# A change to a kernel

A Trainium2 kernel in raw Bass. Each change is traced through the code before it is run; then its result is given, and at the end why.

## The inputs

From the reference program:

~~~python
D_MODEL = 1024
BATCH = 1
SEQ = 512
DEPTH = 2
N_MIXERS = 3
GRID_W = 64
EPS = 1e-6
N_HEADS = 16
HEAD_DIM = D_MODEL // N_HEADS
N_KV_HEADS = 4
Q_BLOCK = 128
ROPE_THETA = 10000.0
HY_ORDER = 2
HY_EMB_DIM = 33
HY_FILTER_WIDTH = 64
HY_FAST_DECAY = 0.3
HY_SLOW_DECAY = 1.5
HY_TARGET = 1e-2
S5_GROUP = 16
S5_GROUPS = D_MODEL // S5_GROUP
S5_STATE = 64
S5_DT_MIN = 1e-3
S5_DT_MAX = 1e-1
D_FF = 2816
DEPTH_2 = 1
HEAD_DIM_2 = 64
N_HEADS_SWA = D_MODEL // (2 * HEAD_DIM_2)
N_KV_SWA = max(1, N_HEADS_SWA // 4)
N_HEADS_FOX = D_MODEL // (2 * HEAD_DIM_2)
WINDOW = 128
BLOCK = 128
D_FF_2 = ((8 * D_MODEL // 3 + 127) // 128) * 128
CONV_WIDTH = 3
NEG = -1e30
Q_A = N_HEADS_SWA * HEAD_DIM_2
KV_A = N_KV_SWA * HEAD_DIM_2
Q_B = N_HEADS_FOX * HEAD_DIM_2
F_B = N_HEADS_FOX
D_IN = Q_A + 2 * KV_A + 3 * Q_B + F_B
D_MIX = Q_A + Q_B
_drawn_inputs = setup_inputs
def setup_inputs(seed=0):
    out = dict(first_inputs(seed))
    for name, value in second_inputs(seed + 1).items():
        if name != "x":
            out[name + "_2"] = value
    return out
def setup_inputs(seed=0):
    import zlib
    import numpy as np
    out = dict(_drawn_inputs(seed))
    spreads = {}
    factors = {'norm1_g': 4.119,
     'norm2_g': 6.176,
     'final_g': 2.676,
     'attn_q_gain': 8.0,
     'attn_k_gain': 8.0,
     'hy_conv_b': 4.703,
     'hy_f_b1': 4.968,
     'hy_f_b2': 3.024,
     'hy_f_freq': 8.0,
     'ffn_conv_b': 8.0,
     'g_attn_2': 6.253,
     'sinks_2': 198.89,
     'g_mlp_2': 3.548,
     'conv_b_2': 8.0}
    for name, (base, spread) in spreads.items():
        noise = np.random.default_rng([zlib.crc32(name.encode()), seed]).standard_normal(out[name].shape)
        drawn = base * np.exp(spread * noise) if base else spread * noise
        out[name] = __import__('jax').numpy.asarray(drawn.astype(out[name].dtype))
    for name, factor in factors.items():
        out[name] = (out[name] * factor).astype(out[name].dtype)
    return out
~~~

## The kernel

This version passes the check below. Parts that the changes do not touch are left out, as marked.

~~~python
import math
import concourse.bass as bass
import numpy as np
from concourse import mybir
from concourse.alu_op_type import AluOpType as ALU
F32 = mybir.dt.float32
F32R = mybir.dt.float32r
ACT = mybir.ActivationFunctionType
AX = mybir.AxisListType
P = 128
L = 512
D = 1024
KT = D // P
LT = L // P
# ... lines 15 to 28 left out
ORDERS = 2
EMB = 33
FW = 64
# ... lines 32 to 51 left out
VECTOR_ROWS = _at
PT_TILES = -(-VECTOR_ROWS // P)
# ... lines 54 to 98 left out
def build_program(nc, A, C, out):
    CONST0 = 16512
    X0 = CONST0 + 8192
    HH0 = X0 + KT * L * 4
    HL0 = HH0 + KT * L * 4
    UNIT = 2 * KT * P
    RAW0 = HL0 + KT * L * 4
    HI0 = RAW0 + 2 * UNIT * 4
    LO0 = HI0 + 2 * UNIT * 4
    AREA = LO0 + 2 * UNIT * 4
# ... lines 109 to 111 left out
    def at(name, offset, shape, dt=F32):
        return nc.alloc_sbuf_tensor_at(name, shape, dt, offset=offset)
    def sizeof(shape):
        return 4 * int(np.prod(shape[1:]))
    def region(start, *wanted):
        made = []
        for name, shape, dt in wanted:
            made.append(at(name, start, shape, dt))
            start += (sizeof(shape) + 31) // 32 * 32
            assert start <= TOP, name
        return made
    (ident, ones, eps_col, vec, mod, gsc, silu_c, head_mean, swap_m, gain_cols, fcols, rms_cols, rstd_cols,
     mxs, nmx, sums, recs, es, bf_col, sink_b, nrm_cols) = region(
        CONST0,
        ("ident", [P, P], F32), ("ones_col", [P, 2], F32), ("eps_col", [P, 1], F32),
        ("vec", [P, VECTOR_ROWS], F32), ("mod", [P, 3, 6 * KT], F32), ("gsc", [P, 3, 2, KT], F32),
        ("silu_c", [P, 2, KT], F32), ("head_mean", [P, 2], F32), ("swap_m", [P, P], F32),
        ("gain_cols", [P, 2], F32), ("fcols", [FW, 3], F32), ("rms_cols", [P, 2, 8], F32),
# ... lines 130 to 132 left out
    x = at("x_res", X0, [P, KT, L])
    hh = at("h_hi", HH0, [P, KT, L], F32R)
    hl = at("h_lo", HL0, [P, KT, L], F32R)
    raw = [at(f"w_raw{i}", RAW0 + i * UNIT * 4, [P, UNIT]) for i in range(2)]
    whi = [at(f"w_hi{i}", HI0 + i * UNIT * 4, [P, UNIT], F32R) for i in range(2)]
    wlo = [at(f"w_lo{i}", LO0 + i * UNIT * 4, [P, UNIT], F32R) for i in range(2)]
    ada_raw = [at(f"ada_raw{i}", ADA0 + i * TRIPLE * 4, [P, TRIPLE]) for i in range(2)]
# ... lines 140 to 154 stand in the diff
        ("dif_h", [P, LT, 512], F32R), ("dif_l", [P, LT, 512], F32R))
    assert AREA + 65536 <= ADA0
    arg, turns = region(AREA + 32768, ("sin_arg", [FW, L], F32), ("sin_turns", [FW, L], F32))
    x_rows = at("x_rows", HH0, [P, LT, D])
    NORM0 = AREA + 57344
    nsq, nt1, nacc = region(NORM0, ("norm_sq", [P, 2, 512], F32), ("norm_t", [P, 2, 512], F32),
                            ("norm_sum", [P, 512], F32))
    assert NORM0 + 10240 <= ADA0
    qh, kh, vh, rope, qsq, qf, qt = region(
        AREA, ("q_heads", [HD, HEADS, L], F32), ("k_heads", [HD, KV_HEADS, L], F32),
        ("v_rows", [P, LT, KV_HEADS * HD], F32), ("rope_sb", [P, 2, L], F32),
        ("q_sq", [P, 2, 512], F32), ("q_f", [P, 2, 512], F32), ("q_t", [P, 2, 512], F32))
    rx, = region(AREA + 61440, ("head_factors", [P, 2, 512], F32))
    assert AREA + 65536 <= ADA0
    probs1, = region(AREA + 45056, ("probs1", [P, 2, 512], F32))
    probsT1, = region(AREA + 49152, ("probsT1", [P, 2, LT, 512], F32))
    hid_h, hid_l, fc, fs, fh = region(
        AREA, ("hid_h", [P, FH, L], F32R), ("hid_l", [P, FH, L], F32R), ("conv_g", [P, 2, L], F32),
        ("silu_g", [P, 2, L], F32), ("hid_f", [P, 2, L], F32))
    fv, = region(AREA + 69632, ("conv_v", [P, 2, L], F32))
# ... lines 175 to 198 left out
    raw_done, hi_done, used = sem("raw_done"), sem("hi_done"), sem("units_used")
    ada_in = [sem("ada_in0"), sem("ada_in1")]
    ada_st, ada_mm, ada_ev = sem("ada_steps"), sem("ada_columns"), sem("ada_mods")
    prep = sems("prep", "small vecs consts x trans cols silu")
    sn = sems("sin", "pe chain act")
    fl = sems("filt", "in fb fbused fa as_ pm nmm nrec nbt nrow phi plo mhi mlo sp ev st")
    xs = sems("xload", "in pe ev")
    def load(sp, r, it, parts):
        if r >= 2:
            sp.wait_ge(raw_done, r - 1 + 2 * it)
        for dst, src in parts(raw[r % 2]):
            sp.dma_start(dst, src).then_inc(raw_in[r % 2], 16)
    def split_hi(act, r, s, it, n):
        act.wait_ge(raw_in[r % 2], 32 * (r // 2 + 1) + 32 * it)
        if s >= 2:
            act.wait_ge(used, s - 1 + 2 * it)
        nc.scalar.activation(whi[s % 2][:, :n], raw[r % 2][:, :n], ACT.Copy).then_inc(hi_done, 1)
    def split_lo(dve, r, s, it, n):
        dve.wait_ge(hi_done, s + 1 + 2 * it)
        nc.vector.tensor_tensor(wlo[s % 2][:, :n], raw[r % 2][:, :n], whi[s % 2][:, :n].bitcast(F32),
                                ALU.subtract).then_inc(raw_done, 1)
    def three_pass(out_ap, lhs, rhs, first, last, check=True):
# ... lines 221 to 234 left out
    def split_ahead(eng, split, n_units, r0, s0, n_el, nxt, body, take=2):
# ... lines 236 to 243 left out
    ring = {}
# ... lines 245 to 252 left out
        ring[name] = (r_at, s_at, n_el, units)
        r_at += units
        s_at += units if weights else 0
    def cols2(w, c0, it_step, it, c1=None):
        src = w.rearrange("(k p) n -> p k n", p=P)
# ... lines 258 to 266 left out
        src = w[half * FH * P:(half + 1) * FH * P, :].rearrange("(k p) n -> p k n", p=P)
# ... lines 268 to 281 left out
    def tile_of(t, i, it, step, sl=slice(None)):
# ... lines 283 to 305 left out
    def ada_step(dve, T, c, it):
        dve.wait_ge(ada_in[c % 2], 16 * (4 * T + c // 2 + 1) + 16 * it)
        dve.wait_ge(ada_st, 9 * T + 1 + c + 2 * it)
        which = T // 4
        s = silu_c[:, which, c:c + 1] if isinstance(it, int) else silu_c[:, which, bass.ds(c + 2 * it, 1)]
        nc.vector.scalar_tensor_tensor(ada_acc[:], ada_raw[c % 2][:], s, ada_acc[:], ALU.mult, ALU.add)\
          .then_inc(ada_st, 1)
    def ada_columns(pe, T):
        pe.wait_ge(ada_st, 9 * T + 9)
        for i in range(3 * KT):
            last = nc.tensor.matmul(bank[6][:, i:i + 1], ada_acc[:, i * P:(i + 1) * P], ones[:, 0:1], start=True, stop=True)
        last.then_inc(ada_mm, 1)
    def ada_mods(dve, T):
# ... lines 319 to 324 left out
        nc.vector.tensor_tensor(m, bank[6][:, 0:3 * KT], vec[:, bias:bias + 3 * KT], ALU.add).then_inc(ada_ev, 1)
        dve.wait_ge(ada_ev, 2 * T + 1)
        nc.vector.scalar_tensor_tensor(gsc[:, b, h, :], m[:, KT:2 * KT], 1.0, vec[:, gain:gain + KT],
                                       ALU.add, ALU.mult).then_inc(ada_ev, 1)
    vec_pieces = []
    for name, n in VECTORS:
# ... lines 331 to 335 left out
        while done < n:
            g = COL[name] + done
            take = min(n - done, P - g % P)
            vec_pieces.append((vec_raw[g % P:g % P + take, g // P, :], rows[done:done + take, :]))
# ... lines 340 to 343 left out
    SMALL = [(ident[:], C["identity"]), (head_mean[:], C["head_mean"]), (swap_m[:], C["swap"]),
# ... lines 345 to 348 left out
    FIRST = [(zt[:], C["pos_t"]), (fw1[:], A["hy_f_w1"][0]), (fw2[:], A["hy_f_w2"][0]),
             (fcols[:, 0:1], column("hy_f_b1")), (fcols[:, 1:2], column("hy_f_b2")), (fcols[:, 2:3], column("hy_f_freq"))]
    FILT = [(fw3[:], A["hy_f_w3"][0]), (decay[:], C["decay"].rearrange("(t p) d -> p t d", p=P))]
    def table_parts(table, part):
        src = C[table][part].rearrange("(t p) k -> p t k", p=P)
        def parts(slot):
            v = slot[:].rearrange("p (t k) -> p t k", t=LT)
# ... lines 356 to 384 stand in the diff
        nc.scalar.activation(silu_c[:].rearrange("p a k -> p (a k)"), vec[:, COL["c"]:COL["c"] + 2 * KT], ACT.Silu)\
          .then_inc(prep["silu"], 1)
    def sin_pe(pe):
        pe.wait_ge(prep["small"], 16 * len(FIRST))
        nc.tensor.matmul(bank[0][0:FW, :], fw1[:], zt[:], start=True, stop=True).then_inc(sn["pe"], 1)
        pe.wait_ge(sn["act"], 1)
        nc.tensor.matmul(bank[1][0:FW, :], fw2[:], a1[:], start=True, stop=True).then_inc(sn["pe"], 1)
    def sin_dve(dve):
        n = 0
        for i in range(2):
            dve.wait_ge(sn["pe"], i + 1)
            for step in range(6):
                if n:
                    dve.wait_ge(sn["chain"], n)
                if step == 0:
                    if i:
                        dve.wait_ge(sn["act"], i)
                    ins = nc.vector.tensor_scalar(arg[:], bank[i][0:FW, :], fcols[:, i:i + 1], fcols[:, 2:3], ALU.add, ALU.mult)
                elif step == 1:
                    ins = nc.vector.tensor_scalar(turns[:], arg[:], 1.0 / TWO_PI, ROUND, ALU.mult, ALU.add)
# ... lines 405 to 414 left out
    def sin_act(act):
        for i, dst in enumerate((a1, a2)):
            act.wait_ge(sn["chain"], 6 * (i + 1))
            nc.scalar.activation(dst[:], arg[:], ACT.Sin).then_inc(sn["act"], 1)
    fl_st = [sem("filt_stored0"), sem("filt_stored1")]
    GROUPS = 2 * ORDERS
    tab_done = sem("tk_tables")
    def tables_act(act, name, hi):
        r0 = ring[name][0]
        for part in range(2):
            act.wait_ge(raw_in[(r0 + part) % 2], 32 * ((r0 + part) // 2 + 1))
            nc.scalar.activation(hi[:, part], raw[(r0 + part) % 2][:].rearrange("p (t k) -> p t k", t=LT), ACT.Copy)\
              .then_inc(tab_done, 1)
    def tables_dve(dve, name, hi, lo, before):
        r0 = ring[name][0]
        for part in range(2):
            dve.wait_ge(tab_done, before + part + 1)
            nc.vector.tensor_tensor(lo[:, part], raw[(r0 + part) % 2][:].rearrange("p (t k) -> p t k", t=LT),
                                    hi[:, part].bitcast(F32), ALU.subtract).then_inc(raw_done, 1)
    def filt_mm(pe, n):
# ... lines 435 to 441 left out
        ins.then_inc(fl["fb"], 1)
    def norm_mm(pe, n):
        pe.wait_ge(fl["fa"], n + 1)
        if n >= LT and n % LT == 0:
            pe.wait_ge(fl["nrec"], 2 * (n // LT))
        for b in range(4):
            ins = nc.tensor.matmul(bank[7][:, b:b + 1], asum[:, n % 2, b * P:(b + 1) * P], ones[:, 0:1],
                                   start=(n % LT == 0 and b == 0), stop=(n % LT == LT - 1), skip_group_check=True)
        ins.then_inc(fl["nmm"], 1)
    def norm_row_mm(pe, g):
# ... lines 452 to 454 left out
        for b in range(4):
            ins = nc.tensor.transpose(bank[6][:, b * P:(b + 1) * P], nrm_cols[:, b:b + 1].broadcast_to([P, P]), ident[:])
        ins.then_inc(fl["nbt"], 1)
    def spectra_mm(pe, g, part, k):
        e = 8 * g + 4 * part + k
        if e >= 2:
            pe.wait_ge(fl["ev"], e - 1)
        src = ((sum_h, sum_l), (dif_h, dif_l))[part]
        for t in range(LT):
            if k == 0:
                pe.wait_ge(fl["mlo" if part else "plo"], LT * g + t + 1)
            ks = slice(k * P, (k + 1) * P)
            ins = three_pass(bank[4 + e % 2][:], (tk_h[:, part, t, ks], tk_l[:, part, t, ks]),
                             (src[0][:, t], src[1][:, t]), t == 0, t == LT - 1)
        ins.then_inc(fl["sp"], 1)
    def filter_pe(pe):
        pe.wait_ge(sn["act"], 2)
# ... lines 472 to 489 stand in the diff
        def fb(n):
            g, t = divmod(n, LT)
            dve.wait_ge(fl["fb"], n + 1)
            if n >= 2:
                dve.wait_ge(fl["pm"], n - 1)
                dve.wait_ge(fl["as_"], n - 1)
            dec = decay[:, t, (g % 2) * 512:(g % 2) * 512 + 512]
            nc.vector.tensor_tensor(fwd[:, n % 2], bank[2 * (n % 2)][:], dec, ALU.mult)
            ins = nc.vector.tensor_tensor(bwd[:, n % 2], bank[2 * (n % 2) + 1][:], dec, ALU.mult)
            if t == 0:
                ins.then_inc(step, 1)
                chain[0] += 1
                dve.wait_ge(step, chain[0])
                ins = nc.vector.memset(bwd[0:1, n % 2, :], 0.0)
            ins.then_inc(fl["fbused"], 1)
        def asum_(n):
            dve.wait_ge(fl["as_"], n + 1)
            if n >= 2:
                dve.wait_ge(fl["nmm"], n - 1)
            nc.vector.tensor_tensor(asum[:, n % 2], afwd[:], abwd[:], ALU.add).then_inc(fl["fa"], 1)
        def lo(n, part):
            dve.wait_ge(fl["mhi" if part else "phi"], n + 1)
            src, h, l_ = ((sum_f, sum_h, sum_l), (dif_f, dif_h, dif_l))[part]
            nc.vector.tensor_tensor(l_[:, n % LT], src[:, n % LT], h[:, n % LT].bitcast(F32), ALU.subtract)\
              .then_inc(fl["mlo" if part else "plo"], 1)
# ... lines 515 to 519 left out
        def ev(g, part, k):
            e = 8 * g + 4 * part + k
            dve.wait_ge(fl["sp"], e + 1)
            dve.wait_ge(fl["nrow"], g + 1)
            if e >= 2:
                dve.wait_ge(fl_st[e % 2], 16 * (e // 2))
            nc.vector.tensor_tensor(spec_out[:, e % 2], bank[4 + e % 2][:], rn_row[:], ALU.mult).then_inc(fl["ev"], 1)
        dve.wait_ge(fl["in"], 32)
        for n in range(LT):
# ... lines 529 to 538 stand in the diff
            m = LT * (g + 1)
            more = g + 1 < GROUPS
# ... lines 541 to 572 stand in the diff
            if n:
                act.wait_ge(fl["fa"], n)
            nc.scalar.activation(afwd[:], fwd[:, n % 2], ACT.Abs)
            nc.scalar.activation(abwd[:], bwd[:, n % 2], ACT.Abs).then_inc(fl["as_"], 1)
        def hi(n, part):
            act.wait_ge(fl["pm"], n + 1)
            if n >= LT:
# ... lines 580 to 589 stand in the diff
            act.wait_ge(fl["nbt"], g + 1)
            if g:
                act.wait_ge(fl["ev"], 8 * g)
            nc.scalar.activation(rn_row[:], bank[6][:], ACT.Copy).then_inc(fl["nrow"], 1)
            if g + 1 < GROUPS:
                for t in range(LT):
# ... lines 596 to 598 left out
    def filter_pool(pool):
        for n in range(GROUPS * LT):
# ... lines 601 to 605 left out
            nc.gpsimd.tensor_tensor(sum_f[:, t], fwd[:, n % 2], bwd[:, n % 2], ALU.add)
            nc.gpsimd.tensor_tensor(dif_f[:, t], fwd[:, n % 2], bwd[:, n % 2], ALU.subtract).then_inc(fl["pm"], 1)
# ... lines 608 to 610 left out
    def filter_sp(sp):
        for e in range(8 * GROUPS):
            g, part, k = e // 8, e // 4 % 2, e % 4
            o, dh = divmod(g, 2)
            sp.wait_ge(fl["ev"], e + 1)
            sp.dma_start(spectra[o, 2 * dh:2 * dh + 2, :, k, part, :].rearrange("q p c -> p q c"),
                         spec_out[:, e % 2].rearrange("p (q c) -> p q c", q=2)).then_inc(fl_st[e % 2], 16)
    def xload_sp(sp):
        sp.wait_ge(fl["fbused"], GROUPS * LT)
        sp.dma_start(x_rows[:], A["x"][0].rearrange("(t p) d -> p t d", p=P)).then_inc(xs["in"], 16)
    def xload_pe(pe):
        pe.wait_ge(xs["in"], 16)
        for k in range(KT):
            if k >= 4:
                pe.wait_ge(xs["ev"], k - 3)
# ... lines 626 to 637 stand in the diff
    class Norm:
        def __init__(self, ready, scale, shift, mods, nxt=None):
            self.s = norm_sems
            self.late = (ring[nxt][0] + 1, ring[nxt][1] + 1, ring[nxt][2]) if nxt else None
            self.ready, self.scale, self.shift, self.mods = ready, scale, shift, mods
            self.a, self.b, self.m = KT * norm_count["norms"], norm_count["norms"], KT * norm_count["modulated"]
# ... lines 644 to 656 stand in the diff
              .then_inc(s["rt"], 1)
            if self.late:
                r, su, n_el = self.late
                split_hi(act, r, su, 0, n_el)
            if self.shift is not None:
# ... lines 662 to 676 stand in the diff
                nc.gpsimd.tensor_tensor(wlo[su % 2][:, :n_el], raw[r % 2][:, :n_el], whi[su % 2][:, :n_el].bitcast(F32),
                                        ALU.subtract).then_inc(raw_done, 1)
        def pe(self, pe):
            s = self.s
            pe.wait_ge(s["ac"], ADDS * (self.b + 1))
            for t, src in enumerate((nacc, nsq[:, 0], nsq[:, 1])):
                if t:
                    pe.wait_ge(s["sq"], self.a + KT - 2 + t)
                for b in range(LT):
                    ins = nc.tensor.matmul(bank[7][:, b:b + 1], src[:, b * P:(b + 1) * P], ones[:, 0:1],
                                           start=(t == 0 and b == 0), stop=(t == 2), skip_group_check=True)
            ins.then_inc(s["st"], 1)
            pe.wait_ge(s["rc"], self.b + 1)
            for b in range(LT):
                ins = nc.tensor.transpose(bank[6][:, b * P:(b + 1) * P], rstd_cols[:, 0, b:b + 1].broadcast_to([P, P]), ident[:])
            ins.then_inc(s["bc"], 1)
        def dve(self, dve):
# ... lines 694 to 699 left out
            dve.wait_ge(self.ready[0], self.ready[1] + KT)
            for t in range(KT + 1):
# ... lines 702 to 711 left out
                if t >= 1:
                    dve.wait_ge(s["hi"], self.m + t)
                    nc.vector.scalar_tensor_tensor(hl[:, t - 1], nt1[:, (t - 1) % 2], self.shift(t - 1),
                                                   hh[:, t - 1].bitcast(F32), ALU.add, ALU.subtract).then_inc(s["lo"], 1)
            if self.late:
                dve.wait_ge(raw_done, self.late[0] + 1)
    def mod_norm(ready, b, h, nxt=None):
        return Norm(ready, lambda t: gsc[:, b, h, t:t + 1],
                    lambda t: mod[:, b, h * 3 * KT + t:h * 3 * KT + t + 1], 2 * (2 * b + h) + 2, nxt)
# ... lines 721 to 725 left out
    rp_in, qk = sem("rope_in"), sems("qk", "h0 qf st sw t rt rc rx bc done vd rot")
    NQK = 2 * 5
    qkv_r, qkv_s = ring["qkv"][0], ring["qkv"][1]
# ... lines 729 to 739 left out
    def project_pair(pe, s, dsts, ready):
        w = slot_w(s)
        for k in range(KT):
            pe.wait_ge(ready[0], ready[1] + k + 1)
# ... lines 744 to 757 left out
    def qkv_pe(pe, norm):
        def stat(T):
# ... lines 760 to 765 left out
            ins.then_inc(qk["st"], 1)
# ... lines 767 to 775 left out
rx[:, T % 2, b * P:(b + 1) * P], ident[:])
            ins.then_inc(qk["bc"], 1)
        for i in range(6):
            pe.wait_ge(raw_done, qkv_r + i + 1)
            if i < 5:
                for h in range(2):
# ... lines 782 to 788 left out
                    elif T > 1:
                        project(qkv_s + i, h, bank[T % 4][:]).then_inc(used if h else qk["h0"], 1)
# ... lines 791 to 812 left out
    def qkv_act(act, splits):
        def tile_in(T):
            if T % 2:
                act.wait_ge(used, qkv_s + T // 2 + 1)
            else:
                act.wait_ge(qk["h0"], T // 2 + 1)
            if T >= 2:
                act.wait_ge(qk["st"], T - 1)
# ... lines 821 to 824 left out
        def root(T):
            act.wait_ge(qk["st"], T + 1)
# ... lines 827 to 836 left out
        act.wait_ge(used, qkv_s + 6)
# ... lines 838 to 840 left out
    def qkv_dve(dve, splits):
# ... lines 842 to 848 left out
        def rotate(T):
# ... lines 850 to 855 left out
            nc.vector.tensor_tensor(qt[:, T % 2], qt[:, T % 2], qf[:, T % 2], ALU.add).then_inc(qk["rot"], 1)
# ... lines 857 to 877 left out
    class Attend:
# ... lines 879 to 885 left out
        def last(self, t):
# ... lines 887 to 933 left out
        def act(self, act, extra=None):
            s, steps = self.s, self.steps
            def move(i):
                h, t = steps[i]
                act.wait_ge(s["tr"], self.i0 + i + 1)
                if h >= 2:
                    act.wait_ge(s["o"], self.h0 + h - 1)
                n = self.width(t) // P
                nc.scalar.activation(self.probsT[:, h % 2, 0:n, t * P:(t + 1) * P],
                                     bank[3 + i % 2][:, 0:n * P].rearrange("p (k q) -> p k q", k=n), ACT.Copy).then_inc(s["pt"], 1)
            def heads_out(j):
                act.wait_ge(s["o"], self.h0 + 2 * j + 2)
                nc.scalar.activation(hh[:, self.tile0 + j], bank[5][:], ACT.Copy).then_inc(s["oh"], 1)
            for i, (h, t) in enumerate(steps):
                act.wait_ge(s["nm"], self.i0 + i + 1)
                if i >= 2:
                    act.wait_ge(s["tr"], self.i0 + i - 1)
                w = self.width(t)
                if self.kind == "alibi":
                    nc.scalar.activation(es[:, i % 4:i % 4 + 1], sink_b[:, h:h + 1], ACT.Exp, bias=nmx[:, i % 4:i % 4 + 1])
                    src, sc = biased[:, i % 2, 0:w], 1.0
                else:
                    src, sc = bank[i % 3][:, 0:w], SCALE
                nc.scalar.activation(self.probs[:, i % 2, 0:w], src, ACT.Exp, bias=nmx[:, i % 4:i % 4 + 1], scale=sc,
                                     accum_out=sums[:, i % 4:i % 4 + 1]).then_inc(s["ex"], 1)
                if i >= 1:
                    move(i - 1)
                if i % LT == 2 and i // LT >= 2 and i // LT % 2 == 0:
                    heads_out(i // LT // 2 - 1)
            move(len(steps) - 1)
            heads_out(self.heads // 2 - 1)
# ... lines 965 to 1022 left out
    class Back:
# ... lines 1024 to 1030 left out
        def pe(self, pe):
            for i in range(4):
                pe.wait_ge(raw_done, self.r0 + i + 1)
# ... lines 1034 to 1045 left out
        def dve(self, dve, split):
            for i in range(4):
                for h in range(2):
# ... lines 1049 to 1053 left out
                    nc.vector.scalar_tensor_tensor(x[:, m], bank[m % 4][:], gate(self.b, 0, m, 0, 0), x[:, m],
                                                   ALU.mult, ALU.add).then_inc(self.s["x"], 1)
        def act(self, act, split):
            for i in range(4):
                split(i)
    class Ffn:
        def __init__(self, b, w_up, w_down, norm, conv_w, conv_b, gate_off, both, nxt, T):
            self.s = sems(f"ffn{b}", "t0 a1 cv cg sl hd hi hl dn xd")
# ... lines 1062 to 1076 left out
        def pe(self, pe):
            s = self.s
            for half in (0, 1):
                r0, s0 = self.up[half][0:2]
                def up(c, it, half=half, r0=r0, s0=s0, gated=False):
                    U = FH * half + c
                    pe.wait_ge(raw_done, r0 + c + 1 + 2 * it)
# ... lines 1084 to 1104 left out
                def down(c, it, half=half, r0=r0, s0=s0):
                    V = KT * half + c
                    pe.wait_ge(raw_done, r0 + c + 1 + 2 * it)
# ... lines 1108 to 1119 left out
        def act(self, act):
            s = self.s
            for half in (0, 1):
                r0, s0, n_el, n = self.up[half]
                def up(c, it, half=half, s0=s0):
                    U = FH * half + c
                    p = U % 2
                    act.wait_ge(s["t0"], U + 1 + 2 * it)
                    g = self.cols(half, c, it, "g")
                    mid = g[2] if self.both else g[1]
                    nc.scalar.activation(fc[:, p], bank[2 * p][:], ACT.Identity, bias=g[3], scale=mid).then_inc(s["a1"], 1)
                    act.wait_ge(used, s0 + c + 1 + 2 * it)
                    if self.both:
                        v = self.cols(half, c, it, "v")
                        nc.scalar.activation(fv[:, p], bank[2 * p + 1][:], ACT.Identity, bias=v[3], scale=v[2]).then_inc(s["a1"], 1)
                    act.wait_ge(s["cg"], U + 1 + 2 * it)
                    nc.scalar.activation(fs[:, p], fc[:, p], ACT.Silu).then_inc(s["sl"], 1)
                    act.wait_ge(s["hd"], U + 1 + 2 * it)
                    nc.scalar.activation(tile_of(hid_h, c, it, 2), fh[:, p], ACT.Copy).then_inc(s["hi"], 1)
                act.preload_act_table(ACT.Silu)
                split_ahead(act, split_hi, n, r0, s0, n_el, self.dn[half][0:3], up)
                nxt = self.up[1][0:3] if half == 0 else self.nxt
                r0, s0, n_el, n = self.dn[half]
                split_ahead(act, split_hi, n, r0, s0, n_el, nxt, lambda c, it: None, 2 - half)
        def cols(self, half, c, it, which):
# ... lines 1145 to 1149 left out
        def dve(self, dve):
            s = self.s
            for half in (0, 1):
                r0, s0, n_el, n = self.up[half]
                def up(c, it, half=half):
# ... lines 1155 to 1157 left out
                    if not self.both:
                        dve.wait_ge(s["a1"], U + 1 + 2 * it)
                        nc.vector.scalar_tensor_tensor(fc[:, p, 1:L], bank[2 * p][:, 0:L - 1], g[0], fc[:, p, 1:L],
                                                       ALU.mult, ALU.add).then_inc(s["cv"], 1)
                        dve.wait_ge(s["cv"], U + 1 + 2 * it)
                        nc.vector.scalar_tensor_tensor(fc[:, p, 0:L - 1], bank[2 * p][:, 1:L], g[2], fc[:, p, 0:L - 1],
                                                       ALU.mult, ALU.add).then_inc(s["cg"], 1)
                        val = bank[2 * p + 1][:]
                    else:
                        v = self.cols(half, c, it, "v")
                        dve.wait_ge(s["a1"], 2 * U + 1 + 4 * it)
                        nc.vector.scalar_tensor_tensor(fc[:, p, 1:L], bank[2 * p][:, 0:L - 1], g[1], fc[:, p, 1:L],
                                                       ALU.mult, ALU.add).then_inc(s["cv"], 1)
                        dve.wait_ge(s["cv"], 3 * U + 1 + 6 * it)
                        nc.vector.scalar_tensor_tensor(fc[:, p, 2:L], bank[2 * p][:, 0:L - 2], g[0], fc[:, p, 2:L],
                                                       ALU.mult, ALU.add).then_inc(s["cg"], 1)
                        dve.wait_ge(s["a1"], 2 * U + 2 + 4 * it)
                        nc.vector.scalar_tensor_tensor(fv[:, p, 1:L], bank[2 * p + 1][:, 0:L - 1], v[1], fv[:, p, 1:L],
                                                       ALU.mult, ALU.add).then_inc(s["cv"], 1)
                        dve.wait_ge(s["cv"], 3 * U + 2 + 6 * it)
                        nc.vector.scalar_tensor_tensor(fv[:, p, 2:L], bank[2 * p + 1][:, 0:L - 2], v[0], fv[:, p, 2:L],
                                                       ALU.mult, ALU.add).then_inc(s["cv"], 1)
# ... lines 1180 to 1187 left out
                nxt = self.up[1][0:3] if half == 0 else self.nxt
# ... lines 1189 to 1193 left out
                def down(c, it, half=half, s0=s0):
# ... lines 1195 to 1197 left out
                    nc.vector.scalar_tensor_tensor(xt, bank[4 + V % 2][:], gate(self.b, 1, c, it, 2), xt,
                                                   ALU.mult, ALU.add).then_inc(s["xd"], 1)
# ... lines 1200 to 1207 left out
    def hyena_sp(sp):
        over(sp, IN_UNITS, lambda c, it: load(sp, in_r + c, it, cols2(A["hy_w_in"][0], 2 * P * c, 4 * P, it)))
        for part in range(2):
            load(sp, ring["td"][0] + part, 0, table_parts("dft_signal", part))
        for i in range(2):
            sp.wait_ge(fl_st[i], 16 * 4 * GROUPS)
# ... lines 1214 to 1216 left out
    def hyena_in_pe(pe, norm):
        def unit(c, it, gated=False):
            pe.wait_ge(raw_done, in_r + c + 1 + 2 * it)
# ... lines 1220 to 1233 left out
    def u_tile(c, it, h, sl=slice(None)):
# ... lines 1235 to 1246 left out
    def hyena_in_dve(dve):
        def unit(c, it):
            for h in range(2):
                dve.wait_ge(hs["m"], 2 * c + h + 1 + 4 * it)
                t1 = u_tile(c, it, h, slice(1, L))
                nc.vector.scalar_tensor_tensor(t1, bank[2 * (c % 2) + h][:, 0:L - 1], dcol("hy_conv_w", 2 * c + h, it, 4), t1,
                                               ALU.mult, ALU.add).then_inc(hs["d1"], 1)
            for h in range(2):
                dve.wait_ge(hs["d1"], 2 * c + h + 1 + 4 * it)
                t0 = u_tile(c, it, h, slice(0, L - 1))
                nc.vector.scalar_tensor_tensor(t0, bank[2 * (c % 2) + h][:, 1:L], dcol("hy_conv_w", 6 * KT + 2 * c + h, it, 4), t0,
                                               ALU.mult, ALU.add).then_inc(hs["d2"], 1)
# ... lines 1259 to 1306 left out
    def hyena_pe(pe):
        for n in range(KT):
            turn_pe(pe, n)
        pe.wait_ge(raw_done, ring["td"][0] + 2)
# ... lines 1311 to 1318 left out
    def hyena_dve(dve):
# ... lines 1320 to 1326 left out
        def product(g):
# ... lines 1328 to 1330 left out
            for k in range(LT):
# ... lines 1332 to 1344 left out
                if k == LT - 1:
                    ins.then_inc(raw_done, 1)
                nc.vector.tensor_tensor(y_f[:, 1], pt1[:, 1], pt2[:, 0], ALU.add).then_inc(hs["yf"], 1)
# ... lines 1348 to 1398 left out
    hy = sems("hybrid", "in hp ea ed ft fc fb ch fa aux wfh stored ones")
# ... lines 1400 to 1402 left out
    def hybrid_sp(sp):
# ... lines 1404 to 1411 left out
        sp.wait_ge(hy["fb"], 1)
        for i, src in enumerate((f_8, f_m8)):
# ... lines 1414 to 1416 left out
        for i, dst in enumerate((qfx[HD:HD + 1], kfx[HD + 1:HD + 2])):
            sp.dma_start(dst, gates[i].unsqueeze(0)).then_inc(hy["aux"], 16)
    def hybrid_pool(pool):
        pool.wait_ge(n6.done[0], n6.done[1] + KT)
        pool.wait_ge(raw_done, win_r + 2)
# ... lines 1422 to 1439 left out
    def hybrid_pe(pe, norm):
        for i in range(9):
            pe.wait_ge(raw_done, win_r + i + 1)
# ... lines 1443 to 1482 left out
    def tile_ready(eng, T):
        if T % 2:
            eng.wait_ge(used, win_s + T // 2 + 1)
        else:
            eng.wait_ge(hy["hp"], T // 2 + 1)
# ... lines 1488 to 1508 left out
    def hybrid_dve(dve, splits):
# ... lines 1510 to 1516 left out
        for T in range(18):
# ... lines 1518 to 1531 left out
            if T == 10:
# ... lines 1533 to 1539 left out
                nc.vector.tensor_scalar(f_m8[:], f_n[:], -1.0 / SCALE, None, ALU.mult).then_inc(hy["fb"], 1)
    fo = sems("out", "pe ev")
    fo_dma = sem("out_stored")
    def out_pe(pe, norm):
        pe.wait_ge(norm.done[0], norm.done[1] + KT)
        for i in range(2 * LT):
            t, half = divmod(i, 2)
            if i >= 4:
                pe.wait_ge(fo["ev"], i - 3)
            for k in range(4):
                ins = nc.tensor.transpose(bank[i % 4][:, k * P:(k + 1) * P], x[:, 4 * half + k, t * P:(t + 1) * P], ident[:])
            ins.then_inc(fo["pe"], 1)
    def out_act(act):
        for i in range(2 * LT):
            t, half = divmod(i, 2)
            act.wait_ge(fo["pe"], i + 1)
            nc.scalar.activation(out_rows[:, t, half * 512:half * 512 + 512], bank[i % 4][:], ACT.Copy).then_inc(fo["ev"], 1)
    def out_sp(sp):
        for t in range(LT):
            sp.wait_ge(fo["ev"], 2 * t + 2)
            sp.dma_start(out[0, t * P:(t + 1) * P, :], out_rows[:, t]).then_inc(fo_dma, 16)
        sp.wait_ge(fo_dma, 16 * LT)
    back1 = Back("wo", "wo", A["attn_w_o"][0], 0, (hh, hl), lambda k: [(attn1.s["ol"], attn1.j0 + k + 1)])
# ... lines 1563 to 1569 stand in the diff
    n4 = mod_norm((back2.s["x"], 0), 1, 1, "up1_0")
    ffn1 = Ffn(1, A["ffn_w_up"][1], A["ffn_w_down"][1], n4, "ffn_conv_w", "ffn_conv_b", 0, False, ring["win"][0:3], 4)
    n5 = Norm((ffn1.s["xd"], KT), lambda t: col("final_g", t), None, None)
    n6 = mod_norm(n5.done, 2, 0, "win")
    n7 = mod_norm((back3.s["x"], 0), 2, 1, "up2_0")
    ffn2 = Ffn(2, A["w_up_2"], A["w_down_2"], n7, "conv_w_2", "conv_b_2", FF, True, None, None)
    n8 = Norm((ffn2.s["xd"], KT), lambda t: col("g_final_2", t), None, None)
    def ahead(split, eng, key, nxt):
        r0, s0, n_el, n = ring[key]
        def go(i):
            if i + 2 < n:
                split(eng, r0 + i + 2, s0 + i + 2, 0, n_el)
            elif nxt and not (i + 1 == n and nxt.startswith("up")):
                r, s, m, _ = ring[nxt]
                split(eng, r + i + 2 - n, s + i + 2 - n, 0, m)
        return go
    with nc.Block() as block:
        @block.sync
        def _(sp):
            prep_sp(sp)
            for i in range(2):
                load(sp, qkv_r + i, 0, cols2(A["attn_w_qkv"][0], 2 * P * i, 0, 0))
            filter_sp(sp)
            xload_sp(sp)
            sp.wait_ge(fl["ev"], 8 * GROUPS)
            sp.dma_start(rope[:], C["rope"].rearrange("s p l -> p s l")).then_inc(rp_in, 16)
            for i in range(2, 6):
                load(sp, qkv_r + i, 0, cols2(A["attn_w_qkv"][0], 2 * P * i, 0, 0))
# ... lines 1598 to 1602 left out
            hybrid_sp(sp)
            back3.sp(sp)
            ffn2.sp(sp)
            out_sp(sp)
        @block.gpsimd
        def _(pool):
# ... lines 1609 to 1615 stand in the diff
            for T in (2, 3):
                ada_load_first(pool, T)
                ada_load_rest(pool, T)
            n3.pool(pool)
            n4.pool(pool)
            pool.wait_ge(used, out_s + 4)
            for T in (4, 5):
                ada_load_first(pool, T)
                ada_load_rest(pool, T)
            n5.pool(pool)
            n6.pool(pool)
            hybrid_pool(pool)
            n7.pool(pool)
            n8.pool(pool)
# ... lines 1630 to 1645 stand in the diff
            n2.act(act)
            ffn0.act(act)
            n3.act(act)
            hyena_in_act(act)
            hyena_act(act)
            back2.act(act, ahead(split_hi, act, "hyout", "up1_0"))
# ... lines 1652 to 1655 left out
            hybrid_act(act, ahead(split_hi, act, "win", "wout"))
            swa.act(act)
            fox.act(act)
            back3.act(act, ahead(split_hi, act, "wout", "up2_0"))
            n7.act(act)
            ffn2.act(act)
            n8.act(act)
# ... lines 1663 to 1675 stand in the diff
            attn1.dve(dve, lambda i: ada_step(dve, 1, i // 8, 0) if i % 8 == 5 else None)
            ada_mods(dve, 1)
            back1.dve(dve, ahead(split_lo, dve, "wo", "up0_0"))
            n2.dve(dve)
            ffn0.dve(dve)
            n3.dve(dve)
            ada_step(dve, 3, KT - 1, 0)
            hyena_in_dve(dve)
            hyena_dve(dve)
            back2.dve(dve, ahead(split_lo, dve, "hyout", "up1_0"))
# ... lines 1686 to 1689 left out
            ada_step(dve, 5, KT - 1, 0)
            hybrid_dve(dve, ahead(split_lo, dve, "win", "wout"))
            swa.dve(dve)
            fox.dve(dve)
            back3.dve(dve, ahead(split_lo, dve, "wout", "up2_0"))
            n7.dve(dve)
            ffn2.dve(dve)
# ... lines 1697 to 1704 stand in the diff
            xload_pe(pe)
            n1.pe(pe)
            qkv_pe(pe, n1)
            attn1.pe(pe, [(qk["done"], NQK), (qk["vd"], 1)])
            ada_columns(pe, 1)
            back1.pe(pe)
# ... lines 1711 to 1734 left out
def kernel(**inputs):
# ... lines 1736 to 1739 left out
    for name in USED_INPUTS:
        a = np.ascontiguousarray(inputs[name])
        arrays[f"in_{name}"] = a
        A[name] = nc.dram_tensor(f"in_{name}", a.shape, mybir.dt.from_np(a.dtype), kind="ExternalInput").ap()
    for name, a in shape_constants().items():
        a = np.ascontiguousarray(a)
        arrays[f"table_{name}"] = a
        C[name] = nc.dram_tensor(f"table_{name}", a.shape, mybir.dt.from_np(a.dtype), kind="ExternalInput").ap()
# ... lines 1748 to 1751 left out
~~~

## The check

Each version is built for the chip and then run in the instruction-level simulator with its race detector on. The run must end, and the outputs must be finite and agree with the reference within bounds. A version can fail by a data race, a semaphore race, a deadlock, NaN or inf, wrong values, a read of memory that it has not written, or a refusal by the build. The simulator fills memory that was never written with NaN and refuses most reads of bytes that still belong to an earlier tile.

## Change 1, to the kernel above

~~~diff
--- before.py
+++ after.py
@@ -140,15 +140,16 @@
     ada_acc = at("ada_acc", ADA0 + 2 * TRIPLE * 4, [P, TRIPLE])
     bank = [nc.alloc_psum_tensor(f"bank{i}", [P, 512], F32) for i in range(8)]
     spectra = nc.dram_tensor("spectra", (ORDERS, NCH, P, LT, 2, CH), F32).ap()
-    vec_raw = at("vec_raw", X0, [P, PT_TILES, P])
     sum_f, dif_f = region(X0, ("sum_f", [P, LT, 512], F32), ("dif_f", [P, LT, 512], F32))
     decay = at("decay_sb", HH0, [P, LT, D])
     fw3 = at("fw3", HL0, [FW, 4 * D])
-    fwd, bwd, afwd, abwd, asum, spec_out, rn_row, zt, a1, a2, fw1, fw2 = region(
+    fwd, bwd, afwd, abwd, asum, spec_out, rn_row, zt, a1, a2, fw1, fw2, vec_raw = region(
         HI0, ("fwd", [P, 2, 512], F32), ("bwd", [P, 2, 512], F32), ("afwd", [P, 512], F32),
         ("abwd", [P, 512], F32), ("asum", [P, 2, 512], F32), ("spec_out", [P, 2, 512], F32),
         ("rn_row", [P, 512], F32), ("pos_sb", [EMB, L], F32), ("a1", [FW, L], F32),
-        ("a2", [FW, L], F32), ("fw1", [EMB, FW], F32), ("fw2", [FW, FW], F32))
+        ("a2", [FW, L], F32), ("fw1", [EMB, FW], F32), ("fw2", [FW, FW], F32),
+        ("vec_raw", [P, PT_TILES, P], F32))
+    assert HI0 + 29184 + sizeof([P, PT_TILES, P]) <= AREA
     tk_h, tk_l, sum_h, sum_l, dif_h, dif_l = region(
         AREA, ("tk_h", [P, 2, LT, 512], F32R), ("tk_l", [P, 2, LT, 512], F32R),
         ("sum_h", [P, LT, 512], F32R), ("sum_l", [P, LT, 512], F32R),
@@ -356,29 +357,32 @@
             return [(v[:, t:t + 2, :], src[:, t:t + 2, :]) for t in (0, 2)]
         return parts
     def prep_sp(sp):
+        for dst, src in FIRST[:3]:
+            sp.dma_start(dst, src).then_inc(prep["small"], 16)
+        for dst, src in FILT:
+            sp.dma_start(dst, src).then_inc(fl["in"], 16)
+        for part in range(2):
+            load(sp, ring["tk"][0] + part, 0, table_parts("dft_kernel", part))
         for dst, src in vec_pieces:
             sp.dma_start(dst, src).then_inc(prep["vecs"], 16)
-        for part in range(2):
-            load(sp, ring["tk"][0] + part, 0, table_parts("dft_kernel", part))
-        for dst, src in FILT:
-            sp.dma_start(dst, src).then_inc(fl["in"], 16)
     def prep_act(act):
-        for dst, src in FIRST:
+        for dst, src in FIRST[3:]:
             act.dma_start(dst, src).then_inc(prep["small"], 16)
         for dst, src in SMALL:
             act.dma_start(dst, src).then_inc(prep["consts"], 16)
-    def prep_dve(dve):
+    def ones_dve(dve):
         nc.vector.memset(ones[:], 1.0)
         nc.vector.memset(eps_col[:], EPS).then_inc(prep["cols"], 1)
+    def prep_dve(dve):
         dve.wait_ge(prep["trans"], 1)
-        nc.vector.tensor_copy(vec[:, 0:4 * P], bank[6][:, 0:4 * P])
-        nc.vector.tensor_copy(vec[:, 4 * P:VECTOR_ROWS], bank[7][:, 0:VECTOR_ROWS - 4 * P]).then_inc(prep["cols"], 1)
+        nc.vector.tensor_copy(vec[:, 0:4 * P], bank[4][:, 0:4 * P])
+        nc.vector.tensor_copy(vec[:, 4 * P:VECTOR_ROWS], bank[5][:, 0:VECTOR_ROWS - 4 * P]).then_inc(prep["cols"], 1)
     def prep_pe(pe):
         pe.wait_ge(prep["vecs"], 16 * len(vec_pieces))
         pe.wait_ge(prep["consts"], 16 * len(SMALL))
         for t in range(PT_TILES):
             n = min(P, VECTOR_ROWS - t * P)
-            last = nc.tensor.transpose(bank[6 + t // 4][:, (t % 4) * P:(t % 4) * P + n], vec_raw[0:n, t, :], ident[0:n, 0:n])
+            last = nc.tensor.transpose(bank[4 + t // 4][:, (t % 4) * P:(t % 4) * P + n], vec_raw[0:n, t, :], ident[0:n, 0:n])
         last.then_inc(prep["trans"], 1)
     def silu_act(act):
         act.wait_ge(prep["cols"], 2)
@@ -472,18 +476,23 @@
         pe.wait_ge(fl["in"], 32)
         for n in range(LT):
             filt_mm(pe, n)
+        for t in range(LT):
+            norm_mm(pe, t)
+        prep_pe(pe)
         pe.wait_ge(raw_done, 2)
+        pe.wait_ge(prep["cols"], 2)
         for g in range(GROUPS):
-            for t in range(LT):
-                norm_mm(pe, LT * g + t)
             for part in range(2):
                 for k in range(LT):
                     spectra_mm(pe, g, part, k)
                     if part == 0 and k == 0:
                         norm_row_mm(pe, g)
-                    nxt = {(0, 1): 0, (0, 2): 1, (1, 0): 2, (1, 1): 3}.get((part, k))
+                    nxt = {(0, 0): 0, (0, 1): 1, (0, 3): 2, (1, 0): 3}.get((part, k))
                     if nxt is not None and g + 1 < GROUPS:
                         filt_mm(pe, LT * (g + 1) + nxt)
+                    for t in {(0, 3): [0], (1, 0): [1], (1, 1): [2], (1, 2): [3]}.get((part, k), []):
+                        if g + 1 < GROUPS:
+                            norm_mm(pe, LT * (g + 1) + t)
     def filter_dve(dve):
         chain = [0]
         step = sem("filt_zero_row")
@@ -529,10 +538,12 @@
             fb(n)
             if n:
                 asum_(n - 1)
+        tables_dve(dve, "tk", tk_h, tk_l, 0)
         asum_(LT - 1)
         for n in range(LT):
             lo(n, 0)
         rec(0)
+        prep_dve(dve)
         dve.wait_ge(prep["silu"], 1)
         ada_zero(dve, 0)
         for g in range(GROUPS):
@@ -541,32 +552,33 @@
             for t in range(LT):
                 lo(LT * g + t, 1)
             ev(g, 0, 0)
-            ev(g, 0, 1)
             if more:
                 fb(m)
-            ev(g, 0, 2)
+            ev(g, 0, 1)
             if more:
                 fb(m + 1)
                 asum_(m)
+            ev(g, 0, 2)
+            ada_step(dve, 0, 2 * g, 0)
+            if more:
+                asum_(m + 1)
             ev(g, 0, 3)
             if more:
-                asum_(m + 1)
-            ada_step(dve, 0, 2 * g, 0)
+                fb(m + 2)
             ev(g, 1, 0)
-            if more:
-                fb(m + 2)
-            ev(g, 1, 1)
             if more:
                 fb(m + 3)
                 asum_(m + 2)
+            ev(g, 1, 1)
+            if more:
                 asum_(m + 3)
                 for t in range(LT):
                     lo(m + t, 0)
-            ada_step(dve, 0, 2 * g + 1, 0)
             ev(g, 1, 2)
-            ev(g, 1, 3)
             if more:
                 rec(g + 1)
+            ada_step(dve, 0, 2 * g + 1, 0)
+            ev(g, 1, 3)
     def filter_act(act):
         def abs_(n):
             act.wait_ge(fl["fbused"], n + 1)
@@ -580,10 +592,12 @@
                 act.wait_ge(fl["sp"], 8 * (n // LT - 1) + 4 * (part + 1))
             src, h = ((sum_f, sum_h), (dif_f, dif_h))[part]
             nc.scalar.activation(h[:, n % LT], src[:, n % LT], ACT.Copy).then_inc(fl["mhi" if part else "phi"], 1)
+        tables_act(act, "tk", tk_h)
         for n in range(LT):
             abs_(n)
         for n in range(LT):
             hi(n, 0)
+        silu_act(act)
         for g in range(GROUPS):
             for t in range(LT):
                 hi(LT * g + t, 1)
@@ -626,12 +640,17 @@
             for t in range(LT):
                 ins = nc.tensor.transpose(bank[k % 4][:, t * P:(t + 1) * P], x_rows[:, t, k * P:(k + 1) * P], ident[:])
             ins.then_inc(xs["pe"], 1)
-    def xload_act(act):
+    def xload_act(act, norm):
         act.wait_ge(fl["plo"], GROUPS * LT)
         act.wait_ge(fl["mlo"], GROUPS * LT)
         for k in range(KT):
             act.wait_ge(xs["pe"], k + 1)
             nc.scalar.activation(x[:, k], bank[k % 4][:], ACT.Copy).then_inc(xs["ev"], 1)
+            norm.square(act, k)
+            if k == 3:
+                for i in range(2):
+                    act.wait_ge(fl_st[i], 16 * 4 * GROUPS)
+                split_hi(act, qkv_r, qkv_s, 0, UNIT)
     norm_sems = sems("norm", "sq ac st rt rc bc t1 hi lo")
     ADDS = KT - 3
     norm_count = {"norms": 0, "modulated": 0}
@@ -644,13 +663,17 @@
             norm_count["norms"] += 1
             norm_count["modulated"] += shift is not None
             self.done = (norm_sems["lo"], self.a)
+        def square(self, act, t):
+            act.wait_ge(self.ready[0], self.ready[1] + t + 1)
+            if t >= 2:
+                act.wait_ge(self.s["ac"], ADDS * self.b + max(t - 2, 1))
+            nc.scalar.activation(nsq[:, t % 2], x[:, t], ACT.Square).then_inc(self.s["sq"], 1)
         def act(self, act):
+            for t in range(KT):
+                self.square(act, t)
+            self.factors_act(act)
+        def factors_act(self, act):
             s = self.s
-            for t in range(KT):
-                act.wait_ge(self.ready[0], self.ready[1] + t + 1)
-                if t >= 2:
-                    act.wait_ge(s["ac"], ADDS * self.b + max(t - 2, 1))
-                nc.scalar.activation(nsq[:, t % 2], x[:, t], ACT.Square).then_inc(s["sq"], 1)
             act.preload_act_table(ACT.Sqrt)
             act.wait_ge(s["st"], self.b + 1)
             nc.scalar.activation(rms_cols[:, 0, 0:LT], bank[7][:, 0:LT], ACT.Sqrt, bias=eps_col[:], scale=1.0 / D)\
@@ -662,15 +685,19 @@
                 for t in range(KT):
                     act.wait_ge(s["t1"], self.m + t + 1)
                     nc.scalar.activation(hh[:, t], nt1[:, t % 2], ACT.Identity, bias=self.shift(t)).then_inc(s["hi"], 1)
-        def pool(self, pool):
+        def add_squares(self, eng, ops):
             s = self.s
             if self.b:
-                pool.wait_ge(s["st"], self.b)
+                eng.wait_ge(s["st"], self.b)
             for t in range(1, KT - 2):
-                pool.wait_ge(s["sq"], self.a + t + 1)
+                eng.wait_ge(s["sq"], self.a + t + 1)
                 if t >= 2:
-                    pool.wait_ge(s["ac"], ADDS * self.b + t - 1)
-                nc.gpsimd.tensor_tensor(nacc[:], nsq[:, 0] if t == 1 else nacc[:], nsq[:, t % 2], ALU.add).then_inc(s["ac"], 1)
+                    eng.wait_ge(s["ac"], ADDS * self.b + t - 1)
+                ops.tensor_tensor(nacc[:], nsq[:, 0] if t == 1 else nacc[:], nsq[:, t % 2], ALU.add).then_inc(s["ac"], 1)
+        def pool(self, pool):
+            self.add_squares(pool, nc.gpsimd)
+            self.split_late(pool)
+        def split_late(self, pool):
             if self.late:
                 r, su, n_el = self.late
                 pool.wait_ge(hi_done, su + 1)
@@ -1563,7 +1590,7 @@
     back2 = Back("hyout", "hyout", A["hy_w_out"][0], 1, (z_h, z_l), lambda k: [(hs["zl2"], k + 1)])
     back3 = Back("wout", "wout", A["w_out_2"], 2, (hh, hl),
                  lambda k: [(swa.s["ol"], swa.j0 + k + 1)] if k < 4 else [(fox.s["ol"], fox.j0 + k - 3)])
-    n1 = mod_norm((xs["ev"], 0), 0, 0)
+    n1 = mod_norm((xs["ev"], 0), 0, 0, "qkv")
     n2 = mod_norm((back1.s["x"], 0), 0, 1, "up0_0")
     ffn0 = Ffn(0, A["ffn_w_up"][0], A["ffn_w_down"][0], n2, "ffn_conv_w", "ffn_conv_b", 0, False, ring["hyin"][0:3], 2)
     n3 = mod_norm((ffn0.s["xd"], KT), 1, 0, "hyin")
@@ -1609,7 +1636,7 @@
             ada_load_first(pool, 0)
             filter_pool(pool)
             ada_load_first(pool, 1)
-            n1.pool(pool)
+            n1.split_late(pool)
             qkv_pool(pool)
             ada_load_rest(pool, 1)
             n2.pool(pool)
@@ -1630,16 +1657,10 @@
         @block.scalar
         def _(act):
             prep_act(act)
-            silu_act(act)
             sin_act(act)
-            tables_act(act, "tk", tk_h)
             filter_act(act)
-            for i in range(2):
-                act.wait_ge(fl_st[i], 16 * 4 * GROUPS)
-            split_hi(act, qkv_r, qkv_s, 0, UNIT)
-            split_hi(act, qkv_r + 1, qkv_s + 1, 0, UNIT)
-            xload_act(act)
-            n1.act(act)
+            xload_act(act, n1)
+            n1.factors_act(act)
             qkv_act(act, ahead(split_hi, act, "qkv", "wo"))
             attn1.act(act)
             back1.act(act, ahead(split_hi, act, "wo", "up0_0"))
@@ -1663,13 +1684,12 @@
             out_act(act)
         @block.vector
         def _(dve):
-            prep_dve(dve)
+            ones_dve(dve)
             sin_dve(dve)
-            tables_dve(dve, "tk", tk_h, tk_l, 0)
             filter_dve(dve)
             ada_mods(dve, 0)
+            n1.add_squares(dve, nc.vector)
             split_lo(dve, qkv_r, qkv_s, 0, UNIT)
-            split_lo(dve, qkv_r + 1, qkv_s + 1, 0, UNIT)
             n1.dve(dve)
             qkv_dve(dve, ahead(split_lo, dve, "qkv", "wo"))
             ada_zero(dve, 1)
@@ -1697,8 +1717,6 @@
             n8.dve(dve)
         @block.tensor
         def _(pe):
-            prep_pe(pe)
-            pe.wait_ge(prep["cols"], 2)
             sin_pe(pe)
             filter_pe(pe)
             ada_columns(pe, 0)
~~~

### Trace

1. Diff by hunk.
- `vec_raw` moves from X0 to the end of the HI0 region, with an assert against AREA.
- `prep_sp` and `prep_act` re-deal the FIRST, FILT, tk and vec DMAs. `ones_dve` leaves `prep_dve`. The transposes move from banks 6/7 to 4/5.
- `filter_pe`: the first norms and `prep_pe` come before `raw_done` 2; `filt_mm` and `norm_mm` interleave differently.
- `filter_dve` gains `tables_dve` and `prep_dve` and a new order. `filter_act` gains `tables_act` and `silu_act`.
- `xload_act` squares as it goes and splits qkv unit 0 at k==3.
- Norm: `square`, `factors_act`, `add_squares` and `split_late` are carved out. n1 gets nxt "qkv", so `late` = (qkv_r+1, qkv_s+1, UNIT).
- Engine bodies: Pool runs only `n1.split_late`; DVE runs `add_squares`, then one `split_lo`; the second explicit split goes.

2. Space. fwd, bwd, asum, spec_out: 4 x 4096 = 16384. afwd, abwd, rn_row, zt, a1, a2: 6 x 2048 = 12288. fw1, fw2: 512. The sum is 29184, matching the assert. HI0 to AREA is 32768, leaving 3584 bytes, seven tiles of 512. VECTOR_ROWS is left out; the old and new copies from a second bank put it above 512. No overflow is shown.

3. Does anything overwrite `vec_raw` early? It lies in wlo[1]. The first write to wlo[1] is the late split, long after `prep_pe`: it needs `st` from PE, whose queue has passed `prep_pe`, and matmuls complete in program order. Closed. At the old address, sum_f no longer shares its bytes.

4. `prep["small"]` is now raised by SP (3) and ACT (3); `sin_pe` waits for 16*6 = 96, the whole total, so no subset can meet it. `ones` is read by `norm_mm` before the `cols` wait, but `norm_mm` waits on `fa`, raised by DVE after both memsets. `ident` is first read in `prep_pe` behind `consts`.

5. Banks 4/5: PE waits `cols` 2, raised after both `prep_dve` copies, before `spectra_mm(0,0,0)` writes bank 4. `cols` 1 and 2 both come from DVE. Closed.

6. Start-up cycle? DVE fb(2) needs `pm` 1 and `as_` 1; ACT reaches `abs_` after `tables_act`, which waits only for DMAs. DVE then runs tables, asum_(3), lo, rec(0), prep_dve. PE's norm_mm(0..3) need fa 1..4, then prep_pe, then `raw_done` 2, already raised by DVE. `silu_act` waits for `cols` 2 after the hi(n,0). It drains. A few of the Pool's waits in `filter_pool` are left out.

7. Steady group, g=0, m=4. PE: e=0, row, filt 4; e=1, filt 5; e=2 waits ev 1; e=3 waits ev 2, filt 6, norm 4 (fa 5, nrec 2 from rec(0)). DVE: ev0, fb4, ev1, fb5, asum4, ev2; fa 5 precedes ev2, and e=3 needs only ev 2. e=4 needs ev 3; then filt 7 and norm 5 (fa 6 from asum5, before ev3). DVE fb6 follows filt 6. e=5 needs ev 4, norm 6 needs fa 7 (asum6 before ev5). e=6 needs ev 5, norm 7 needs fa 8 (asum7 after ev5, whose nmm wait is 6, norm 5). rec(1) follows ev6. asum6 waits nmm 5, norm 4. No cycle. For g=3, `more` is false on both sides and PE skips both lists.

8. xload and squares. nsq starts at AREA+57344, where dif_l lies. square(0) follows xs["pe"] 1, and those transposes follow every spectra matmul in PE order. nsq slot: square(2) waits ac 1, DVE's add for t=1, which waits sq 2. square(4) waits ac 2. No cycle; DVE gets there after `ada_mods(dve, 0)`, whose matmuls precede `xload_pe`.

9. whi[0] (fwd, bwd) is written at k==3: `plo` and `mlo` full imply Pool finished its sums. wlo[0] holds spec_out and rn_row; hi_done 1 follows both fl_st waits. Closed.

10. `raw_done` now. tk's two increments give 2. qkv_r = 2 and qkv_s = 0 if qkv follows tk, as the `raw_done` wait of 2 and the parities suggest. Unit 0: DVE `split_lo` raises it to 3. Unit 1: Pool's `split_late` raises it to 4. Question: what orders Pool's increment after DVE's?
Pool: `pool.wait_ge(hi_done, su + 1)` = 2, then the subtract with `.then_inc(raw_done, 1)`. hi_done 2 comes from `split_hi(act, r, su, 0, n_el)` in `factors_act`, directly after the Sqrt, behind `act.wait_ge(s["st"], self.b + 1)`. `st` comes from PE after `ac` ≥ 5 and the last squares. `ac` 5 is DVE's last `add_squares`, issued before `split_lo(dve, qkv_r, ...)`. So the chain leaves DVE ahead of its split; `split_hi` itself waits for raw_in only, since s = 1 skips `used`. Nothing on this path follows DVE's unit 0.

11. Who waits on 3? SP: load r=4 does `sp.wait_ge(raw_done, r - 1)` = 3 and overwrites raw[0]; PE: `pe.wait_ge(raw_done, qkv_r + i + 1)` = 3 for unit 0. SP's wait can be met by Pool's increment with DVE still reading raw[0] and writing wlo[0]. PE also waits for n1's outputs, which come after `split_lo` in DVE's queue, so its data is covered; SP has no such cover in the printed lines.

12. Do the other late norms have this gap? back1's split of up0_0 unit 0 happens at i=2, and the i=3 residual adds, later on the same DVE queue, raise `x`, which gates the squares and so `st`. There Pool's increment follows DVE's. The tail `dve.wait_ge(raw_done, self.late[0] + 1)` orders only the next DVE splits after Pool's. In the old n1 both qkv splits were on DVE, so a single engine counted.

13. By ordinary timing DVE's split ends before the Sqrt, the ACT split and the slower Pool subtract; numbers would come out right. The order is nevertheless not enforced, and a race detector judges the enforced order.

14. Weighing: space, banks 4/5, the group schedule and the nsq slots close. The open fault is the wait for `raw_done` 3, which increments from two unordered engines can meet. A resulting raw[0] overwrite would be its consequence. Forecast: a semaphore race is reported on `raw_done` around n1; the residual doubt is whether the detector flags it when DVE happens to arrive first.

Verdict before the run: it fails with a semaphore race (chance of passing: 27 in 100).

### Result

The version failed with a semaphore race.

~~~text
SemaphoreRace: Pool (I-975) increments semaphore 102:raw_done from 3 to 4 and is not ordered after SP (I-267)'s wait for it >= 3, which can be met by DVE (I-4407) (incremented it to 3) and also by this update: on hardware the wait may pass after either.
~~~

## Trying a fix

Steps 10 and 11 found it: Pool (I-975) is `split_late` of n1 raising `raw_done` from 3 to 4, DVE (I-4407) is unit 0's `split_lo`, SP (I-267) is load 4's wait. Pool must wait for `raw_done` >= 3 (`r`) before its subtract.

~~~diff
--- before.py
+++ after.py
@@ -701,4 +701,5 @@
             if self.late:
                 r, su, n_el = self.late
+                pool.wait_ge(raw_done, r)
                 pool.wait_ge(hi_done, su + 1)
                 nc.gpsimd.tensor_tensor(wlo[su % 2][:, :n_el], raw[r % 2][:, :n_el], whi[su % 2][:, :n_el].bitcast(F32),
~~~

For n1 `r` is 3, so Pool's increment now follows DVE's, and a wait for 3 counts only ordered increments. No cycle arises: DVE's `split_lo` needs only `hi_done` 1 and precedes `n1.dve`. The other late norms gain the same wait, whose count agrees with their closing wait for `self.late[0] + 1`; unit 0 is split before them. Addresses and totals stay. The residual risk is another fault hidden behind this one, likely in left-out lines. Chance of passing: 86 in 100.

The patched version passed the check.

The run confirms that Pool's wait for `raw_done` >= `r` clears the report; the patched version was not run on a chip. It cures the fault and keeps the change. It gives up the freedom of Pool's late subtract to overlap or precede DVE's split of unit 0. For the other late norms, "unit 0 is split before them" rests partly on left-out lines; the completed run bears out that the added wait does not block there.

## Why change 1 failed

A wait for at least a count is sound when any increment it did not count is ordered after the wait or after the increments it counted. The message itself states the failure of this rule. Before the change both qkv splits were on DVE, one engine in order. The late split already stood for the other norms that are given a `nxt`; for up0_0 the `x` adds that follow on DVE appear to order it.

A chip could be harmed: were Pool first, SP's DMA could overwrite raw[0] while DVE reads it. In the simulated run DVE raised the count first, but nothing enforced that order; the version was not run on a chip.

The trace in hindsight. Steps 10 and 11 decided it and hold: the chain to Pool "leaves DVE ahead of its split", and SP's r=4 load waits for 3. Step 9 lists spec_out and rn_row in wlo[0]; zt lies there too, at 22528 to 24576 of the region. Step 12 works out up0_0 alone and leans on the left-out placing of the split in back1; the patched version does not depend on that order, since Pool waits at each late split. Step 10 inferred qkv_r = 2, and the message supports it. Step 13's timing is a guess, and step 14's doubt is settled: the checker objects though DVE did arrive first.

To carry over. When one of several increments of a shared counting semaphore moves to another engine, check that its increment is ordered after each wait for a lower count, or after the increments that such a wait counts; otherwise that wait can be met by the wrong producer. A wait for the count before the new engine adds its own is one way to get that order.
